# A change to a kernel

A Trainium2 kernel in Tile for eight cores. Each change is traced through the code before it is run; then its result is given, and at the end why.

## The inputs

From the reference program:

~~~python
D_MODEL = 1024
BATCH = 1
SEQ = 512
DEPTH = 1
HEAD_DIM = 64
N_Q_HEADS = D_MODEL // HEAD_DIM
N_KV_HEADS = N_Q_HEADS // 4
D_CONV = D_MODEL
CONV_WIDTH = 3
WINDOW = 128
BLOCK = 128
D_FF = ((8 * D_MODEL // 3 + 127) // 128) * 128
EPS = 1e-6
SPLITS = [D_CONV, D_CONV, D_CONV,
          N_Q_HEADS * HEAD_DIM, N_KV_HEADS * HEAD_DIM, N_KV_HEADS * HEAD_DIM,
          D_MODEL, D_MODEL]
D_IN = sum(SPLITS)
kernel_name = "hybrid_gated_conv_swa_encoder_block"
_drawn_inputs = setup_float32
def setup_float32(seed: int = 0) -> dict:
    key = jax.random.key(0)
    ks = jax.random.split(key, 16)
    nrm = jax.random.normal
    f32 = jnp.float32
    L, D = DEPTH, D_MODEL
    return {
        "x": nrm(ks[0], (BATCH, SEQ, D), f32),
        "c": nrm(ks[1], (BATCH, D), f32),
        "w_ada": nrm(ks[2], (L, D, 6 * D), f32) * (0.5 * D ** -0.5),
        "b_ada": nrm(ks[3], (L, 6 * D), f32) * 0.01,
        "norm1_gain": 1.0 + 0.02 * nrm(ks[4], (L, D), f32),
        "w_in": nrm(ks[5], (L, D, D_IN), f32) * D ** -0.5,
        "conv_w": nrm(ks[6], (L, CONV_WIDTH, D_CONV), f32) * CONV_WIDTH ** -0.5,
        "q_gain": 1.0 + 0.02 * nrm(ks[7], (L, HEAD_DIM), f32),
        "k_gain": 1.0 + 0.02 * nrm(ks[8], (L, HEAD_DIM), f32),
        "sink": 0.5 * nrm(ks[9], (L, N_Q_HEADS), f32),
        "w_o": nrm(ks[10], (L, D, D), f32) * D ** -0.5,
        "norm2_gain": 1.0 + 0.02 * nrm(ks[11], (L, D), f32),
        "w_up": nrm(ks[12], (L, D, 2 * D_FF), f32) * D ** -0.5,
        "ffn_conv_w": nrm(ks[13], (L, CONV_WIDTH, D_FF), f32) * CONV_WIDTH ** -0.5,
        "ffn_conv_b": 0.01 * nrm(ks[14], (L, D_FF), f32),
        "w_down": nrm(ks[15], (L, D_FF, D), f32) * D_FF ** -0.5,
    }
def setup_float32(seed=0):
    import zlib
    import numpy as np
    out = dict(_drawn_inputs(seed))
    spreads = {}
    factors = {'b_ada': 4.606,
     'norm1_gain': 7.692,
     'q_gain': 200.0,
     'k_gain': 200.0,
     'sink': 8.0,
     'norm2_gain': 64.0,
     'ffn_conv_b': 200.0}
    for name, (base, spread) in spreads.items():
        noise = np.random.default_rng([zlib.crc32(name.encode()), seed]).standard_normal(out[name].shape)
        drawn = base * np.exp(spread * noise) if base else spread * noise
        out[name] = __import__('jax').numpy.asarray(drawn.astype(out[name].dtype))
    for name, factor in factors.items():
        out[name] = (out[name] * factor).astype(out[name].dtype)
    return out
def setup_inputs():
    return {k: jnp.asarray(v).astype(jnp.bfloat16) for k, v in setup_float32(0).items()}
~~~

## The kernel

This version passes the check below.

~~~python
import numpy as np
import ml_dtypes
from concourse import mybir
import concourse.bass as bass
from concourse.libnrt import PhysicalAddress
from concourse.replica_groups import logical_to_physical_core_id
from concourse.kernels.custom_comms.operand import get_peer_info
ALL = ("core_a", "core_b", "hbm")
def input_shard_spec():
    return {
        "x": (None, ALL, None),
        "c": (None, ALL),
        "w_ada": (None, ALL, None),
        "conv_w": (None, None, ALL),
        "sink": (None, ALL),
        "ffn_conv_w": (None, None, ALL),
        "ffn_conv_b": (None, ALL),
    }
def kernel(tc, ins, outs):
    nc = tc.nc
    bf = mybir.dt.bfloat16
    f32 = mybir.dt.float32
    A = mybir.AluOpType
    F = mybir.ActivationFunctionType
    EPS = 1e-6
    G8 = [list(range(8))]
    x, w_ada, w_in = ins["x"][0], ins["w_ada"][0], ins["w_in"][0]
    w_o, w_up, w_down = ins["w_o"][0], ins["w_up"][0], ins["w_down"][0]
    out = outs[0][0]
    q = np.arange(128)[:, None]
    j = np.arange(384)[None, :]
    dist = np.abs(q + 128 - j)
    nd = np.where(dist <= 128, -dist.astype(np.float32), np.float32(-1e32))
    sel = np.zeros((128, 128), np.float32)
    sel[0:64, 0:64] = sel[0:64, 64:128] = np.eye(64)
    cst_d = nc.inline_tensor(np.concatenate([np.eye(128, dtype=np.float32), sel, nd], 1)[:, 128:].astype(ml_dtypes.bfloat16), name="cst")
    slopes = (2.0 ** (-8.0 * np.arange(1, 17) / 16)).astype(np.float32).reshape(8, 2)
    half = np.repeat([[1.0, 0.0], [0.0, 1.0]], 4, axis=0).astype(np.float32)
    sl_d = nc.inline_tensor(np.concatenate([slopes, half], 1), name="slopes")
    def after(inst, dep):
        tc.add_manual_dep(inst.ins, dep.ins.name,
                          mybir.DependencyInfo(mybir.DependencyClass.Sync, mybir.DependencyReason.DATA),
                          reason="keep the DMA queues free for the exchange")
    with tc.sbuf_pool(name="sb", bufs=1) as P, tc.psum_pool(name="ps", bufs=1) as PS, \
            tc.sbuf_pool(name="wk", bufs=2) as W:
        def bank(tag, shape=(128, 512), dt=f32):
            return PS.tile(list(shape), dt, name=tag, tag=tag, bufs={"mm": 3, "sc": 2, "pT": 1, "oT": 1, "sm": 1}[tag])
        xg = [P.tile([128, 8, 128], bf, name=f"xg{i}") for i in range(4)]
        mod1 = P.tile([128, 8, 16], f32, name="mod1")
        mod2 = P.tile([128, 8, 32], f32, name="mod2")
        zr = P.tile([128, 8, 128], bf, name="zr")
        hp = [P.tile([128, 8, 128], bf, name=f"hp{i}") for i in range(4)]
        sqr = P.tile([128, 8, 128], bf, name="sqr")
        actr = [P.tile([128, 8, 128], bf, name=f"actr{i}") for i in range(3)]
        fing = [P.tile([128, 8, 256], bf, name=f"fing{i}") for i in range(2)]
        xo = P.tile([128, 512], bf, name="xo")
        bufs = xg + [xo, mod1, mod2, zr, sqr] + hp + actr + fing
        with tc.collective(replica_groups=G8, sems=18, shared_outs=[b[:] for b in bufs]) as cc, \
                tc.manual_schedule():
            sem = iter(cc.sems)
            def send(dst, src, how, pattern):
                s = next(sem)
                inc = cc.remote_dma_broadcast_einops(dst[:], src, remote_sem=s, **{how: pattern})
                trig = cc.last_trigger
                cc.wait_inc(s, inc, acquire=[dst[:]])
                return trig
            def peer(arm, rank):
                phys = logical_to_physical_core_id(arm.logical - arm.logical % 8 + rank, arm.node_id_4)
                return PhysicalAddress.from_phys(phys, node_id=arm.node_id_4)
            def send_to_0(dst, src):
                s = next(sem)
                for arm in tc.SwitchCoreId([mybir.EngineType.Pool], n=128):
                    rank = arm.logical % 8
                    to = get_peer_info(arm.pa, peer(arm, 0))
                    cc.remote_dma(dst[:, rank, :], src, remote_sem=s, pid=to.peer_pid, routing_id=to.peer_routing_id,
                                  dma_engine_mask=to.peer_dma_mask)
                    if rank == 0:
                        inc = sum(get_peer_info(peer(arm, r), arm.pa).peer_dma_mask.bit_count() for r in range(8))
                        cc.wait_inc(s, inc, acquire=[dst[:]])
            def send_residual():
                s = next(sem)
                for arm in tc.SwitchCoreId([mybir.EngineType.Pool], n=128):
                    rank = arm.logical % 8
                    p0 = (rank % 2) * 64
                    for d in range(2):
                        to = get_peer_info(arm.pa, peer(arm, d * 4 + rank // 2))
                        cc.remote_dma(xo[p0:p0 + 64, :], xs[:, d * 512:d * 512 + 512], remote_sem=s, pid=to.peer_pid,
                                      routing_id=to.peer_routing_id, dma_engine_mask=to.peer_dma_mask)
                    g = rank % 4
                    inc = sum(get_peer_info(peer(arm, r), arm.pa).peer_dma_mask.bit_count() for r in (2 * g, 2 * g + 1))
                    cc.wait_inc(s, inc, acquire=[xo[:]])
            ld = nc.sync.dma_start
            gd = nc.gpsimd.dma_start
            cT = P.tile([128, 1], bf, name="cT")
            prN = P.tile([24, 128], bf, name="prN")
            prQ = P.tile([8, 128], bf, name="prQ")
            prB = P.tile([64, 128], bf, name="prB")
            cst = P.tile([128, 512], bf, name="cst_sb")
            sel2, negd = cst[0:64, 0:128], cst[:, 128:512]
            ident = P.tile([128, 128], bf, name="ident")
            wada1 = P.tile([128, 2048], bf, name="wada1")
            xs = P.tile([64, 1024], bf, name="xs")
            SEC = {"q": 3072, "cc": 1024, "cu": 2048, "cb": 0, "ga": 4608, "gb": 5632}
            win = {}
            wkv = P.tile([128, 8, 2, 64], bf, name="w_kv")
            def load_win(nm):
                win[nm] = P.tile([128, 8, 128], bf, name="w_" + nm)
                return ld(out=win[nm][:], in_=w_in[:, bass.ds(pid * 128 + SEC[nm], 128)].rearrange("(k p) c -> p k c", p=128))
            sd = nc.scalar.dma_start
            sd(out=wada1[:, 0:1024], in_=w_ada[:, 0:1024])
            nc.scalar.preload_act_table_set("natural_log_exp_and_others")
            ld(out=xs[:], in_=x)
            ld(out=cT[:], in_=ins["c"].rearrange("o p -> p o"))
            sd(out=wada1[:, 1024:2048], in_=w_ada[:, 1024:2048])
            nc.vector.memset(prB[:], 0.0)
            nc.vector.memset(ident[:], 0.0)
            gd(out=prN[8:24, :], in_=ins["b_ada"][0, 0:2048].rearrange("(k p) -> k p", p=128))
            gd(out=prN[0:8, :], in_=ins["norm1_gain"][0].rearrange("(k p) -> k p", p=128))
            nc.gpsimd.affine_select(out=ident[:], in_=ident[:], pattern=[[-1, 128]], compare_op=A.not_equal, fill=1.0, base=0, channel_multiplier=1)
            pid = nc.sync.partition_id()
            win["q"] = P.tile([128, 8, 128], bf, name="w_q")
            def load_q(i):
                return ld(out=win["q"][:, 4 * i:4 * i + 4, :], in_=w_in[i * 512:(i + 1) * 512, bass.ds(pid * 128 + SEC["q"], 128)].rearrange("(k p) c -> p k c", p=128))
            load_q(0)
            kvo = (pid // 2) * 64
            def load_kv(i):
                for r in range(2):
                    d = ld(out=wkv[:, 4 * i:4 * i + 4, r, :], in_=w_in[i * 512:(i + 1) * 512, bass.ds(kvo + 4096 + 256 * r, 64)].rearrange("(k p) c -> p k c", p=128))
                return d
            load_kv(0)
            sinkb = P.tile([128, 2], bf, name="sinkb")
            slp = P.tile([128, 4], f32, name="slp")
            for i, nm in enumerate(("q_gain", "k_gain")):
                gd(out=prQ[i:i + 1, :].rearrange("p (h c) -> p h c", h=2), in_=ins[nm][0:1, :].unsqueeze(1).to_broadcast([1, 2, 64]))
            gd(out=prQ[2:5, :], in_=ins["conv_w"][0])
            gd(out=sinkb[:], in_=ins["sink"][0:1, :].to_broadcast([128, 2]))
            eps = P.tile([128, 1], f32, name="eps")
            nc.vector.memset(eps[:], EPS)
            ones = P.tile([128, 512], bf, name="ones")
            nc.vector.memset(ones[:], 1.0)
            oblk = P.tile([128, 128], bf, name="oblk")
            nc.vector.memset(oblk[:], 0.0)
            nc.vector.memset(oblk[0:64, 0:64], 1.0)
            nc.vector.memset(oblk[64:128, 64:128], 1.0)
            wps = bank("sm")
            for _ in range(7):
                nc.tensor.matmul(wps[:], lhsT=ones[:, 0:128], rhs=ones[:], start=True, stop=True)
            def warm(k, tag="sm"):
                wps = bank(tag)
                for _ in range(k):
                    nc.tensor.matmul(wps[:], lhsT=ones[:, 0:128], rhs=ones[:], start=True, stop=True)
            def matvec(wt, n, bada, name, tag="sc"):
                ps = bank(tag)
                for jj in range(n):
                    nc.tensor.matmul(ps[:, jj:jj + 1], lhsT=wt[:, jj * 128:(jj + 1) * 128], rhs=cact[:], start=True, stop=True)
                ms = P.tile([128, n], f32, name=name)
                return ms, nc.vector.scalar_tensor_tensor(ms[:], bada, 0.125, ps[:, 0:n], op0=A.mult, op1=A.add)
            ce = P.tile([128, 1], f32, name="ce")
            cact = P.tile([128, 1], bf, name="cact")
            sqs = P.tile([64, 1024], bf, name="sqs")
            ss = P.tile([64, 3], f32, name="ss")
            nc.scalar.activation(sqs[:, 0:512], xs[:, 0:512], F.Square, accum_out=ss[:, 0:1])
            nc.vector.tensor_tensor_reduce(sqs[:, 512:1024], xs[:, 512:1024], xs[:, 512:1024], 1.0 / 1024, EPS, A.mult, A.add, ss[:, 1:2])
            nc.scalar.activation(ss[:, 2:3], ss[:, 0:1], F.Ln, scale=1.0 / 1024, bias=ss[:, 1:2])
            nc.scalar.activation(ce[:], cT[:], F.Exp, scale=-1.0)
            nc.vector.tensor_scalar(ce[:], ce[:], 1.0, None, op0=A.add)
            nc.vector.reciprocal(ce[:], ce[:])
            nc.scalar.activation(ss[:, 2:3], ss[:, 2:3], F.Exp, scale=-0.5)
            dgx = P.tile([64, 64], bf, name="dgx")
            nc.vector.tensor_scalar(dgx[:], ident[0:64, 0:64], ss[:, 2:3], None, op0=A.mult)
            nc.vector.tensor_tensor(cact[:], ce[:], cT[:], op=A.mult)
            xl = P.tile([128, 4, 128], bf, name="xl")
            for i in range(4):
                tp = bank(("mm", "mm", "mm", "oT")[i], (128, 2, 64))
                for k in range(2):
                    nc.tensor.matmul(tp[:, k, :], lhsT=xs[:, (2 * i + k) * 128:(2 * i + k + 1) * 128], rhs=dgx[:], start=True, stop=True)
                if i % 2 == 0:
                    nc.vector.tensor_copy(xl[:, i, :], tp[:].rearrange("p k t -> p (k t)"))
                else:
                    xl_op = nc.scalar.copy(xl[:, i, :], tp[:].rearrange("p k t -> p (k t)"))
            pn = bank("sc", (128, 32), bf)
            nc.tensor.transpose(pn[:, 0:24], prN[:], ident[0:24, 0:24])
            prNT = P.tile([128, 24], f32, name="prNT")
            nc.vector.tensor_copy(prNT[:], pn[:, 0:24])
            ms1, ms1_op = matvec(wada1, 16, prNT[:, 8:24], "ms1")
            ms1_op = nc.vector.scalar_tensor_tensor(ms1[:, 8:16], ms1[:, 8:16], 0.125, prNT[:, 0:8], op0=A.add, op1=A.mult)
            send(xg[0], xl[:, 0, :], "repeat", "R p f -> S p R f")
            send(mod1, ms1[:], "repeat", "R p f -> S p R f")
            for i in range(1, 4):
                send(xg[i], xl[:, i, :], "repeat", "R p f -> S p R f")
            for jj in range(3):
                n = 128 if jj < 2 else 96
                sd(out=prB[12 + 3 * jj:15 + 3 * jj, 0:n], in_=ins["ffn_conv_w"][0, :, 128 * jj:128 * jj + n])
            sd(out=prB[21:23, :], in_=ins["ffn_conv_b"][0, 0:256].rearrange("(k p) -> k p", p=128))
            sd(out=prB[23:24, 0:96], in_=ins["ffn_conv_b"][0:1, 256:352])
            send_residual()
            warm(8)
            m1 = P.tile([128, 16], f32, name="m1")
            nc.vector.tensor_reduce(m1[:], mod1[:].rearrange("p r j -> p j r"), axis=mybir.AxisListType.X, op=A.add)
            hT = P.tile([128, 8, 512], bf, name="hT")
            for k in range(8):
                o = hT[:, k, :].rearrange("p (r t) -> p r t", r=8)
                i_ = xg[k // 2][:, :, (k % 2) * 64:(k % 2) * 64 + 64]
                if k % 2 == 1:
                    nc.scalar.activation(o, i_, F.Identity, scale=m1[:, 8 + k:9 + k], bias=m1[:, k:k + 1])
                else:
                    nc.vector.tensor_scalar(o, i_, m1[:, 8 + k:9 + k], m1[:, k:k + 1], op0=A.mult, op1=A.add)
            after(load_kv(1), xl_op)
            after(load_q(1), ms1_op)
            ld(out=slp[:], in_=sl_d[bass.ds(pid, 1), :].to_broadcast([128, 4]))
            ld(out=prB[0:8, :], in_=ins["norm2_gain"][0].rearrange("(k p) -> k p", p=128))
            ld(out=prB[32:64, :], in_=ins["b_ada"][0, 2048:6144].rearrange("(k p) -> k p", p=128))
            ld(out=cst[:], in_=cst_d[:, :])
            load_win("gb")
            for nm in ("cc", "cu", "ga", "cb"):
                load_win(nm)
            chunks = []
            def ldq(out, in_, gate_op=None):
                d = ld(out=out, in_=in_)
                if len(chunks) > 2:
                    after(d, chunks[-3])
                if gate_op is not None:
                    after(d, gate_op)
                chunks.append(d)
            wada2 = P.tile([128, 4096], bf, name="wada2")
            for i in range(2):
                ldq(wada2[:, i * 2048:(i + 1) * 2048], w_ada[:, 2048 + i * 2048:4096 + i * 2048])
            half_c = (pid // 4) * 512
            wo = P.tile([128, 8, 512], bf, name="wo")
            for i in range(2):
                ldq(wo[:, 4 * i:4 * i + 4, :], w_o[i * 512:(i + 1) * 512, bass.ds(half_c, 512)].rearrange("(k p) c -> p k c", p=128))
            wua = P.tile([128, 8, 352], bf, name="wua")
            wug = P.tile([128, 8, 352], bf, name="wug")
            for wt, o in ((wua, 0), (wug, 2816)):
                for i in range(2):
                    ldq(wt[:, 4 * i:4 * i + 4, :], w_up[i * 512:(i + 1) * 512, bass.ds(pid * 352 + o, 352)].rearrange("(k p) c -> p k c", p=128))
            wd = [P.tile([128, 8, 512], bf, name=f"wd{i}") for i in range(3)]
            wdv = w_down.rearrange("(r f) c -> f r c", r=8)
            def load_wd(i, gate_op=None):
                jj, r = i // 4, 2 * (i % 4)
                n = 128 if jj < 2 else 96
                ldq(wd[jj][:n, r:r + 2, :], wdv[jj * 128:jj * 128 + n, r:r + 2, bass.ds(half_c, 512)], gate_op)
            for i in range(3):
                load_wd(i)
            def proj_mm(ps, lhs, ks=range(8)):
                for k in ks:
                    nc.tensor.matmul(ps[:], lhsT=lhs(k), rhs=hT[:, k, :], start=(k == 0), stop=(k == 7))
            def wl(nm):
                return lambda k: win[nm][:, k, :]
            qps = bank("mm")
            kps = bank("mm")
            kvl = lambda k: wkv[:, k, :, :]
            for i in range(2):
                proj_mm(qps, wl("q"), range(2 * i, 2 * i + 2))
                proj_mm(kps, kvl, range(2 * i, 2 * i + 2))
            proj_mm(kps, kvl, range(4, 8))
            ppq = bank("pT", (128, 32), bf)
            nc.tensor.transpose(ppq[:, 0:5], prQ[0:5, :], ident[0:5, 0:5])
            kvs = P.tile([128, 512], bf, name="kvs")
            nc.vector.tensor_copy(kvs[:], kps[:])
            sqk = W.tile([128, 512], bf, name="sqt")
            nc.vector.tensor_tensor(sqk[0:64, :], kvs[0:64, :], kvs[0:64, :], op=A.mult)
            prQT = P.tile([128, 5], f32, name="prQT")
            nc.vector.tensor_copy(prQT[:], ppq[:, 0:5])
            cwf = prQT[:, 2:5]
            nsink = P.tile([128, 2], f32, name="nsink")
            nc.vector.tensor_scalar(nsink[:], sinkb[:], -1.0, None, op0=A.mult)
            qkg = P.tile([128, 1], f32, name="qkg")
            nc.vector.scalar_tensor_tensor(qkg[:], prQT[:, 0:1], 0.125, prQT[:, 1:2], op0=A.mult, op1=A.mult)
            bias = P.tile([128, 2, 384], f32, name="bias")
            for h in range(2):
                nc.vector.tensor_scalar(bias[:, h, :], negd, slp[:, h:h + 1], None, op0=A.mult)
            sbs = {}
            for n in range(3):
                w = 384 if n else 256
                sbs[n] = P.tile([128, 2, 385], f32, name=f"sbs{n}")
                nc.gpsimd.tensor_copy(sbs[n][:, :, w], nsink[:])
            sbs[3] = sbs[0]
            proj_mm(qps, wl("q"), range(4, 8))
            sqq = W.tile([128, 512], bf, name="sqt")
            nc.scalar.activation(sqq[:], qps[:], F.Square)
            kss = bank("sc")
            nc.tensor.matmul(kss[:], lhsT=ones[0:64, 0:128], rhs=sqk[0:64, :], start=True, stop=True)
            kd = bank("sc")
            nc.tensor.matmul(kd[:], lhsT=sel2, rhs=kvs[0:64, :], start=True, stop=True)
            vps = bank("pT", (128, 4, 64), bf)
            for t in range(4):
                nc.tensor.transpose(vps[:, t, :], kvs[64:128, t * 128:(t + 1) * 128], ident[64:128, 64:128])
            gbp = bank("mm")
            proj_mm(gbp, wl("gb"), range(0, 3))
            def rstd(pss):
                r = W.tile([128, 512], f32, name="rqk")
                nc.scalar.activation(r[:], pss[:], F.Ln, scale=1.0 / 64, bias=eps[:])
                nc.scalar.activation(r[:], r[:], F.Exp, scale=-0.5)
                return r
            rk = rstd(kss)
            vt = P.tile([128, 4, 64], bf, name="vt")
            nc.vector.tensor_copy(vt[:], vps[:])
            kn = P.tile([128, 512], bf, name="kn")
            nc.vector.tensor_tensor(kn[:], kd[:], rk[:], op=A.mult)
            qss = bank("sc")
            nc.tensor.matmul(qss[:], lhsT=oblk[:], rhs=sqq[:], start=True, stop=True)
            proj_mm(gbp, wl("gb"), range(3, 8))
            rq = rstd(qss)
            nc.scalar.preload_act_table(F.Tanh)
            qn = P.tile([128, 512], bf, name="qn")
            nc.vector.scalar_tensor_tensor(qn[:], qps[:], qkg[:], rq[:], op0=A.mult, op1=A.mult)
            st = {}
            def scores(n):
                k0, k1 = max(0, n - 1), min(3, n + 1)
                nk = k1 - k0 + 1
                w = nk * 128
                off = (k0 - (n - 1)) * 128
                m = W.tile([128, 2], f32, name="m")
                den = W.tile([128, 2], f32, name="den")
                p = W.tile([128, 2, 386], bf, name="p")
                for h in range(2):
                    sc = bank("sc")
                    nc.tensor.matmul(sc[:, 0:w], lhsT=qn[64 * h:64 * h + 64, n * 128:(n + 1) * 128],
                                     rhs=kn[64 * h:64 * h + 64, k0 * 128:k0 * 128 + w], start=True, stop=True)
                    nc.vector.tensor_tensor_reduce(sbs[n][:, h, 0:w], sc[:, 0:w], bias[:, h, off:off + w], -1.0,
                                                   nsink[:, h:h + 1], A.add, A.min, m[:, h:h + 1])
                st[n] = (k0, nk, p, den, m)
            def exps(n):
                k0, nk, p, den, m = st[n]
                w = nk * 128
                for h in range(2):
                    nc.scalar.activation(p[:, h, 0:w + 1], sbs[n][:, h, 0:w + 1], F.Exp, scale=-1.0, bias=m[:, h:h + 1], accum_out=den[:, h:h + 1])
            def pscale(n):
                k0, nk, p, den, m = st[n]
                nc.vector.reciprocal(den[:], den[:])
                for h in range(2):
                    nc.vector.tensor_scalar(p[:, h, 0:nk * 128], p[:, h, 0:nk * 128], den[:, h:h + 1], None, op0=A.mult)
            def ptrans(n):
                k0, nk, p, den, m = st[n]
                pT = bank("pT", (128, 2, 3, 128), bf)
                pTs = W.tile([128, 2, 3, 128], bf, name="pTs")
                for h in range(2):
                    for kb in range(nk):
                        nc.tensor.transpose(pT[:, h, kb, :], p[:, h, kb * 128:(kb + 1) * 128], ident[:])
                st[n] = (k0, nk, pTs, pT)
            def pcopy(n):
                k0, nk, pTs, pT = st[n]
                nc.scalar.copy(pTs[:, :, 0:nk, :], pT[:, :, 0:nk, :])
            z = P.tile([128, 2, 512], bf, name="z")
            z1 = P.tile([128, 512], f32, name="z1")
            z2 = P.tile([128, 512], f32, name="z2")
            tb = P.tile([128, 512], f32, name="tb")
            def pv(n):
                k0, nk, pTs, _ = st[n]
                oT = bank("oT", (128, 128))
                for h in range(2):
                    for kb in range(nk):
                        nc.tensor.matmul(oT[64 * h:64 * h + 64, :], lhsT=vt[:, k0 + kb, :],
                                         rhs=pTs[:, h, kb, :], start=(kb == 0), stop=(kb == nk - 1))
                st[n] = oT
            def gate(n):
                sl = slice(n * 128, (n + 1) * 128)
                nc.vector.scalar_tensor_tensor(z2[:, sl], tb[:, sl], 1.0, st[n][:], op0=A.add, op1=A.mult)
            nc.scalar.activation(tb[:], gbp[:], F.Tanh, scale=0.5)
            ccp, cup, gap, cbp = bank("mm"), None, None, None
            proj_mm(ccp, wl("cc"), range(0, 2))
            ppb = bank("sm", (128, 64), bf)
            nc.tensor.transpose(ppb[:], prB[:], ident[0:64, 0:64])
            scores(0)
            exps(0)
            prBT = P.tile([128, 64], f32, name="prBT")
            nc.vector.tensor_copy(prBT[:], ppb[:])
            g2n = P.tile([128, 4], f32, name="g2n")
            nc.vector.tensor_scalar(g2n[:], prBT[:, 0:4], slp[:, 2:3], None, op0=A.mult)
            nc.vector.scalar_tensor_tensor(g2n[:], prBT[:, 4:8], slp[:, 3:4], g2n[:], op0=A.mult, op1=A.add)
            fcw = lambda n, tap, jj: prBT[0:n, 12 + 3 * jj + tap:13 + 3 * jj + tap]
            fcb = lambda n, jj: prBT[0:n, 21 + jj:22 + jj]
            proj_mm(ccp, wl("cc"), range(2, 6))
            scores(1)
            exps(1)
            proj_mm(ccp, wl("cc"), range(6, 8))
            pscale(0)
            cup = bank("mm")
            proj_mm(cup, wl("cu"), range(0, 3))
            scores(2)
            ptrans(0)
            pcopy(0)
            exps(2)
            ccs = P.tile([128, 512], f32, name="ccs")
            nc.scalar.copy(ccs[:], ccp[:])
            proj_mm(cup, wl("cu"), range(3, 6))
            pscale(1)
            pv(0)
            scores(3)
            proj_mm(cup, wl("cu"), range(6, 8))
            ptrans(1)
            pcopy(1)
            exps(3)
            gate(0)
            pscale(2)
            ms2, _ = matvec(wada2, 32, prBT[:, 32:64], "ms2", "sm")
            t_m2 = send(mod2, ms2[:], "repeat", "R p f -> S p R f")
            gap = bank("mm")
            proj_mm(gap, wl("ga"), range(0, 3))
            pv(1)
            ptrans(2)
            u = P.tile([128, 512], f32, name="u")
            nc.vector.tensor_tensor(u[:], cup[:], ccs[:], op=A.mult)
            cv = P.tile([128, 512], f32, name="cv")
            nc.scalar.activation(cv[:], u[:], F.Copy, scale=cwf[:, 1:2])
            pcopy(2)
            gate(1)
            pscale(3)
            xop = bank("sm", (128, 4, 128), bf)
            for k in range(4):
                nc.tensor.transpose(xop[:, k, :], xo[:, k * 128:(k + 1) * 128], ident[:])
            proj_mm(gap, wl("ga"), range(3, 8))
            pv(2)
            ptrans(3)
            nc.vector.scalar_tensor_tensor(cv[:, 1:512], u[:, 0:511], cwf[:, 0:1], cv[:, 1:512], op0=A.mult, op1=A.add)
            nc.vector.scalar_tensor_tensor(cv[:, 0:511], u[:, 1:512], cwf[:, 2:3], cv[:, 0:511], op0=A.mult, op1=A.add)
            gate(2)
            ta = P.tile([128, 512], f32, name="ta")
            nc.scalar.activation(ta[:], gap[:], F.Tanh, scale=0.5)
            pcopy(3)
            xoT = P.tile([128, 4, 128], f32, name="xoT", tag="w_q")
            nc.scalar.copy(xoT[:], xop[:])
            wv_ = P.tile([128, 512], f32, name="wv_", tag="ccs")
            nc.vector.scalar_tensor_tensor(wv_[:], ta[:], 1.0, cv[:], op0=A.add, op1=A.mult)
            m2t = P.tile([128, 32], f32, name="m2t")
            nc.vector.tensor_reduce(m2t[:], mod2[:].rearrange("p r j -> p j r"), axis=mybir.AxisListType.X, op=A.add)
            m2 = m2t[:]
            sh2 = P.tile([128, 8], bf, name="sh2")
            nc.vector.tensor_copy(sh2[:], m2[:, 8:16])
            cbs = []
            zsl = (slice(0, 256), slice(256, 416), slice(416, 512))
            for i in range(3):
                cbp = bank("mm", (128, zsl[i].stop - zsl[i].start))
                for k in range(8):
                    nc.tensor.matmul(cbp[:], lhsT=win["cb"][:, k, :], rhs=hT[:, k, zsl[i]], start=(k == 0), stop=(k == 7))
                    if i == 0 and k == 5:
                        pv(3)
                        gate(3)
                cbs.append(cbp)
            NB = [128, 128, 96]
            shp = bank("sm")
            for gi, wt in ((0, wua), (1, wug)):
                for jj in range(3):
                    n = NB[jj]
                    for k in range(8):
                        nc.tensor.matmul(shp[0:n, gi * 3 + jj:gi * 3 + jj + 1], lhsT=wt[:, k, jj * 128:jj * 128 + n], rhs=sh2[:, k:k + 1],
                                         start=(k == 0), stop=(k == 7))
            warm(5, "sc")
            for i in range(3):
                sl = zsl[i]
                nc.vector.tensor_tensor(z1[:, sl], cbs[i][:], wv_[:, sl], op=A.mult)
                nc.vector.tensor_tensor(z[:, 0, sl], z1[:, sl], z2[:, sl], op=A.add)
                if i < 2:
                    nc.scalar.copy(z[:, 1, sl], z[:, 0, sl])
                else:
                    nc.vector.tensor_copy(z[:, 1, sl], z[:, 0, sl])
            t_z = send(zr, z[:].rearrange("p d (g t) -> p (d g) t", g=4), "rearrange", "R p S t -> S p R t")
            nc.scalar.preload_act_table_set("natural_log_exp_and_others")
            m2h = m2.rearrange("p (s h b) -> p s h b", s=4, h=2)
            mo = P.tile([128, 4, 4], f32, name="mo")
            nc.vector.tensor_scalar(mo[:], m2h[:, :, 0, :], slp[:, 2:3], None, op0=A.mult)
            nc.vector.scalar_tensor_tensor(mo[:], m2h[:, :, 1, :], slp[:, 3:4], mo[:], op0=A.mult, op1=A.add)
            g1h = P.tile([128, 4], f32, name="g1h")
            nc.vector.tensor_scalar(g1h[:], mo[:, 0, :], 0.5, None, op0=A.mult)
            a2 = P.tile([128, 4], f32, name="a2")
            nc.vector.scalar_tensor_tensor(a2[:], mo[:, 2, :], 1.0, g2n[:], op0=A.add, op1=A.mult)
            g1a = P.tile([128, 4], f32, name="g1a")
            nc.vector.tensor_tensor(g1a[:], g1h[:], a2[:], op=A.mult)
            xoa = P.tile([128, 4, 128], f32, name="xoa", tag="w_kv")
            nc.gpsimd.tensor_tensor(xoa[:], xoT[:], a2[:].unsqueeze(2).to_broadcast([128, 4, 128]), op=A.mult)
            x1 = P.tile([128, 4, 128], f32, name="x1", tag="w_gb")
            sq1 = P.tile([128, 4, 128], f32, name="sq1")
            sqb = P.tile([128, 128], bf, name="sqb")
            yps = []
            for b in range(4):
                yp = bank(("mm", "mm", "mm", "pT")[b], (128, 128))
                for r in range(8):
                    nc.tensor.matmul(yp[:], lhsT=wo[:, r, b * 128:(b + 1) * 128], rhs=zr[:, r, :], start=(r == 0), stop=(r == 7))
                hs = P.tile([128, 128], bf, name=f"hs{b}")
                nc.vector.scalar_tensor_tensor(hs[:], yp[:], g1a[:, b:b + 1], xoa[:, b, :], op0=A.mult, op1=A.add)
                send(hp[b], hs[:], "repeat", "R p t -> S p R t")
                nc.vector.scalar_tensor_tensor(x1[:, b, :], yp[:], g1h[:, b:b + 1], xoT[:, b, :], op0=A.mult, op1=A.add)
                nc.scalar.activation(sq1[:, b, :], x1[:, b, :], F.Square)
                if b > 1:
                    nc.vector.tensor_tensor(sq1[:, 0, :], sq1[:, 0, :], sq1[:, b - 1, :], op=A.add)
            nc.vector.tensor_tensor(sqb[:], sq1[:, 0, :], sq1[:, 3, :], op=A.add)
            t_sq = send(sqr, sqb[:], "repeat", "R p t -> S p R t")
            for i in range(3, 12):
                load_wd(i, t_sq)
            shb = P.tile([128, 6], f32, name="shb")
            for c0, c1, n in ((0, 2, 128), (2, 3, 96), (3, 5, 128), (5, 6, 96)):
                nc.vector.tensor_copy(shb[0:n, c0:c1], shp[0:n, c0:c1])
            bt = P.tile([128, 3], f32, name="bt")
            am = [P.tile([128, 514], f32 if jj else bf, name=f"am{jj}", ) for jj in range(3)]
            dg = P.tile([128, 3, 128], bf, name="dg")
            for tap in range(3):
                nc.gpsimd.tensor_scalar(dg[:, tap, :], ident[:], fcw(128, tap, 0), None, op0=A.mult)
            for jj in range(3):
                n = NB[jj]
                nc.vector.tensor_tensor(bt[0:n, jj:jj + 1], fcw(n, 0, jj), fcw(n, 1, jj), op=A.add)
                nc.vector.tensor_tensor(bt[0:n, jj:jj + 1], bt[0:n, jj:jj + 1], fcw(n, 2, jj), op=A.add)
                nc.vector.tensor_tensor(bt[0:n, jj:jj + 1], bt[0:n, jj:jj + 1], shb[0:n, jj:jj + 1], op=A.mult)
                nc.vector.tensor_tensor(bt[0:n, jj:jj + 1], bt[0:n, jj:jj + 1], fcb(n, jj), op=A.add)
                nc.vector.tensor_scalar(am[jj][0:n, 0:1], shb[0:n, jj:jj + 1], -1.0, None, op0=A.mult)
                nc.vector.tensor_scalar(am[jj][0:n, 513:514], shb[0:n, jj:jj + 1], -1.0, None, op0=A.mult)
            NB = [128, 128, 96]
            KS = (0, 4, 1, 5, 2, 6, 3, 7)
            def up_mm(ps, wt, jj, ks):
                n = NB[jj]
                for k in ks:
                    nc.tensor.matmul(ps[0:n, :], lhsT=wt[:, k, jj * 128:jj * 128 + n], rhs=hp[k % 4][:, 4 * (k // 4):4 * (k // 4) + 4, :],
                                     start=(k == KS[0]), stop=(k == KS[-1]))
            r2f = P.tile([128, 512], f32, name="r2f")
            r2b = P.tile([128, 512], bf, name="r2b")
            hps = P.tile([128, 8, 512], bf, name="hps")
            def scale(k, eng):
                eng.tensor_tensor(hps[:, k, :], hp[k % 4][:, 4 * (k // 4):4 * (k // 4) + 4, :].rearrange("p g t -> p (g t)"), r2b[:], op=A.mult)
            def gate_mm(ps, jj, ks):
                n = NB[jj]
                for k in ks:
                    nc.tensor.matmul(ps[0:n, :], lhsT=wug[:, k, jj * 128:jj * 128 + n], rhs=hps[:, k, :],
                                     start=(k == KS[0]), stop=(k == KS[-1]))
            gl, at = {}, {}
            def a_mul(ps, jj):
                n = NB[jj]
                nc.vector.tensor_tensor(am[jj][0:n, 1:513], ps[0:n, :], r2f[0:n, :], op=A.mult)
            ats, t2s = {}, {}
            def a_tap(jj, dve=False):
                n = NB[jj]
                ats[jj] = P.tile([128, 512], f32, name=f"at{jj}", tag=("z1", "z2", "ta")[jj])
                nc.scalar.activation(ats[jj][0:n, :], am[jj][0:n, 1:513], F.Identity, scale=fcw(n, 1, jj), bias=bt[0:n, jj:jj + 1])
                if dve:
                    return
                t2s[jj] = P.tile([128, 512], f32, name=f"t2{jj}", tag=("w_cc", "w_cu", "w_ga")[jj])
                nc.scalar.activation(t2s[jj][0:n, :], am[jj][0:n, 2:514], F.Copy, scale=fcw(n, 2, jj))
                nc.gpsimd.tensor_tensor(ats[jj][0:n, :], ats[jj][0:n, :], t2s[jj][0:n, :], op=A.add)
            def a_tap2(jj):
                n = NB[jj]
                nc.vector.scalar_tensor_tensor(ats[jj][0:n, :], am[jj][0:n, 2:514], fcw(n, 2, jj), ats[jj][0:n, :], op0=A.mult, op1=A.add)
            def a_gelu(jj):
                n = NB[jj]
                nc.vector.scalar_tensor_tensor(ats[jj][0:n, :], am[jj][0:n, 0:512], fcw(n, 0, jj), ats[jj][0:n, :], op0=A.mult, op1=A.add)
                gl[jj] = P.tile([128, 512], f32, name=f"gl{jj}", tag=("u", "cv", "tb")[jj])
                nc.scalar.activation(gl[jj][0:n, :], ats[jj][0:n, :], F.Gelu_apprx_tanh)
            act = [P.tile([128, 2, 512], bf, name=f"act{i}") for i in range(3)]
            nc.gpsimd.memset(act[2][96:128, :, :], 0.0)
            def g_post(ps, jj):
                n = NB[jj]
                nc.vector.scalar_tensor_tensor(act[jj][0:n, 0, :], ps[0:n, :], shb[0:n, 3 + jj:4 + jj], gl[jj][0:n, :], op0=A.add, op1=A.mult)
                nc.vector.tensor_copy(act[jj][0:n, 1, :], act[jj][0:n, 0, :])
                return send(actr[jj], act[jj][:].rearrange("p d (g t) -> p (d g) t", g=4), "rearrange", "R p S t -> S p R t")
            ap = [bank("mm") for _ in range(3)]
            for i in range(4):
                for jj in range(3):
                    up_mm(ap[jj], wua, jj, KS[2 * i:2 * i + 2])
                if i == 1:
                    ssp = bank("oT")
                    for d in range(2):
                        nc.tensor.matmul(ssp[:], lhsT=ones[:, 0:128], rhs=sqr[:, 4 * d:4 * d + 4, :], start=(d == 0), stop=(d == 1))
                    nc.scalar.activation(r2f[:], ssp[:], F.Ln, scale=1.0 / 1024, bias=eps[:])
                    nc.scalar.activation(r2b[:], r2f[:], F.Exp, scale=-0.5)
                    nc.scalar.activation(r2f[:], r2f[:], F.Exp, scale=-0.5)
                    nc.scalar.preload_act_table(F.Gelu_apprx_tanh)
            g0, g1 = bank("sc"), bank("sc")
            for k in (3, 7):
                scale(k, nc.gpsimd)
            for k in (0, 4, 1, 5):
                scale(k, nc.vector)
            a_mul(ap[0], 0)
            for k in (2, 6):
                scale(k, nc.vector)
            gate_mm(g0, 0, KS[0:5])
            a_mul(ap[1], 1)
            a_tap(1, True)
            a_mul(ap[2], 2)
            a_tap2(1)
            cps = bank("oT")
            for tap in range(3):
                nc.tensor.matmul(cps[:], lhsT=dg[:, tap, :], rhs=am[0][:, tap:tap + 512], start=(tap == 0), stop=(tap == 2))
            gl[0] = P.tile([128, 512], f32, name="gl0", tag="u")
            nc.scalar.activation(gl[0][:], cps[:], F.Gelu_apprx_tanh, bias=bt[:, 0:1])
            gate_mm(g0, 0, KS[5:8])
            gate_mm(g1, 1, KS)
            a_tap(2)
            g_post(g0, 0)
            a_gelu(1)
            a_gelu(2)
            g_post(g1, 1)
            g2p = bank("mm")
            gate_mm(g2p, 2, KS)
            g_post(g2p, 2)
            x2 = P.tile([128, 4, 128], bf, name="x2")
            dps = [bank(tag, (128, 128)) for tag in ("mm", "mm", "oT", "sm")]
            def down(jj, b):
                n = NB[jj]
                for r in range(8):
                    nc.tensor.matmul(dps[b][:], lhsT=wd[jj][0:n, r, b * 128:(b + 1) * 128], rhs=actr[jj][0:n, r, :],
                                     start=(jj == 0 and r == 0), stop=(jj == 2 and r == 7))
                if jj == 2:
                    nc.vector.scalar_tensor_tensor(x2[:, b, :], dps[b][:], mo[:, 3, b:b + 1], x1[:, b, :], op0=A.mult, op1=A.add)
            def finish(i):
                fp = bank("pT", (128, 2, 128), bf)
                for b in range(2):
                    nc.tensor.transpose(fp[:, b, :], x2[:, 2 * i + b, :], ident[:])
                fin = P.tile([128, 256], bf, name=f"fin{i}")
                op = nc.vector.tensor_copy(fin[:], fp[:].rearrange("p i c -> p (i c)"))
                send_to_0(fing[i], fin[:])
                return op
            for b in range(4):
                down(0, b)
            for b in range(2):
                down(1, b)
            for b in range(2):
                down(2, b)
            down(1, 2)
            finish(0)
            down(1, 3)
            down(2, 2)
            down(2, 3)
            finish(1)
            for arm in tc.SwitchCoreId([mybir.EngineType.SP], n=128):
                if arm.logical % 8 == 0:
                    for i in range(2):
                        for d in range(2):
                            c0 = d * 512 + i * 256
                            ld(out=out[:, c0:c0 + 256].rearrange("(g t) c -> t g c", g=4), in_=fing[i][:, 4 * d:4 * d + 4, :])
~~~

## The check

Each version is built for the chip and then run in the instruction-level simulator with its race detector on. The run must end, and the outputs must be finite and agree with the reference within bounds. A version can fail by a data race, a semaphore race, a deadlock, NaN or inf, wrong values, a read of memory that it has not written, or a refusal by the build. The simulator fills memory that was never written with NaN and refuses most reads of bytes that still belong to an earlier tile. Tile gives a tile its slot at its first write; tiles of one tag take their slots in the order in which the code first writes them, while other ready work may be reordered; a deadlock over slots is found when the kernel is built. The race detector takes semaphore waits and drains, with what follows from them, as order. Queue order serves between TensorE's matmuls and transposes, except in the row-tile case below; on another engine it does not order a compute instruction's write after an earlier compute instruction's read, whatever the distance. It also counts as data races, when nothing orders them, two engines on one PSUM bank and 32-partition quadrant, reads included; two matmuls from different row tiles of one tiling mode into one bank and quadrant; and two Pool instructions in which different Q7 cores both read or both write the same 16 partitions, the cores being counted from each operand's start partition. A wait on an engine's compute instruction covers its earlier compute instructions. Most reads of SBUF or PSUM bytes last written under another tensor's name are refused, padding included.

## Change 1, to the kernel above

~~~diff
--- before.py
+++ after.py
@@ -188,11 +188,6 @@
             send(mod1, ms1[:], "repeat", "R p f -> S p R f")
             for i in range(1, 4):
                 send(xg[i], xl[:, i, :], "repeat", "R p f -> S p R f")
-            for jj in range(3):
-                n = 128 if jj < 2 else 96
-                sd(out=prB[12 + 3 * jj:15 + 3 * jj, 0:n], in_=ins["ffn_conv_w"][0, :, 128 * jj:128 * jj + n])
-            sd(out=prB[21:23, :], in_=ins["ffn_conv_b"][0, 0:256].rearrange("(k p) -> k p", p=128))
-            sd(out=prB[23:24, 0:96], in_=ins["ffn_conv_b"][0:1, 256:352])
             send_residual()
             warm(8)
             m1 = P.tile([128, 16], f32, name="m1")
@@ -212,6 +207,11 @@
             ld(out=prB[32:64, :], in_=ins["b_ada"][0, 2048:6144].rearrange("(k p) -> k p", p=128))
             ld(out=cst[:], in_=cst_d[:, :])
             load_win("gb")
+            for jj in range(3):
+                n = 128 if jj < 2 else 96
+                ld(out=prB[12 + 3 * jj:15 + 3 * jj, 0:n], in_=ins["ffn_conv_w"][0, :, 128 * jj:128 * jj + n])
+            ld(out=prB[21:23, :], in_=ins["ffn_conv_b"][0, 0:256].rearrange("(k p) -> k p", p=128))
+            ld(out=prB[23:24, 0:96], in_=ins["ffn_conv_b"][0:1, 256:352])
             for nm in ("cc", "cu", "ga", "cb"):
                 load_win(nm)
             chunks = []
~~~

### Trace

1. The diff, hunk by hunk.
 - Hunk 1 removes five DMAs issued with `sd` (the Activation queue) that fill `prB` rows 12 to 20, 21 to 22 and 23. They stood between the sends of `xg[1..3]` and `send_residual()`.
 - Hunk 2 adds the same five DMAs with `ld` (the SP queue), after `load_win("gb")` and before the `cc`, `cu`, `ga`, `cb` loads. Destinations, sources and shapes are unchanged; no tag, bank or explicit semaphore is touched.

2. Operands. For `jj` = 0, `prB[12:15, 0:128]` takes `ffn_conv_w[0, :, 0:128]`, shape 3 by 128. For `jj` = 1, `prB[15:18, 0:128]` takes columns 128:256. For `jj` = 2, `prB[18:21, 0:96]` takes columns 256:352. The shard width is 2816/8 = 352, so 256 + 96 ends exactly at the edge. `prB[21:23, :]` takes 256 values as 2 by 128, and `prB[23:24, 0:96]` takes 96. Both sides are bf16, so there is no cast; the Trainium skill ties casts to GpSimd and lets SP issue plain copies. A DMA may start at partition 12. Legal.

3. Names and scope. `n` is assigned in the loop, as before; later users assign their own `n` (`load_wd`, `a_mul`, the `NB` loops). `jj` is likewise rebound. `ld` is defined as `nc.sync.dma_start` well above. Nothing between the two places reads either name: the `m1` reduce and the `hT` loop use `k`, `o`, `i_`. Closed.

4. Who writes `prB` before the moved DMAs? `nc.vector.memset(prB[:], 0.0)` covers 64 rows and 128 columns. The moved writes overlap the memset (WAW), so Tile makes each DMA wait for it. The SP queue already does that for `prB[0:8, :]` and `prB[32:64, :]`. Row 20 and row 23, columns 96 to 127, keep zero from the memset; rows 8 to 11 and 24 to 31 also do. No NaN can come from them.

5. Who reads `prB`? The only reader is `nc.tensor.transpose(ppb[:], prB[:], ident[0:64, 0:64])`, after `scores(0)`'s preceding `proj_mm(ccp, ...)`. It is written later than the moved block in both versions, so it still sees five recorded writers. Do the waits follow the new queue? The access history supplies a wait per DMA processor; the read waits for the completion of each.
 The other DMAs to `prB` touch rows 0:8 and 32:64, disjoint from 12:24, so no overlap between in-flight writes arises.

6. Could the move close a cycle on the SP queue? Under `tc.manual_schedule()` the order on SP becomes `load_kv(1)`, `load_q(1)`, slopes, norm2, b_ada, cst, gb, five new, then cc onward. The first two are held by `after(..., xl_op)` and `after(..., ms1_op)`. `xl_op` is a ScalarE copy and `ms1_op` a VectorE op, both issued before any consumer of the moved rows and depending only on `xs`, `cT`, `wada1`, `prN`, which load earlier in the SP, Activation and Pool queues. The memset is early on VectorE.
 Does anything ahead of the moved loads wait on the transpose `ppb`? The loads of `wada2` and later come behind them; `ms2` uses `prBT` but is after. The chunk gating `after(d, chunks[-3])` looks only at earlier SP chunks. No edge points back.

7. Removed waits. The five DMAs on the Activation queue sat before the `hT` activations. Did they order anything else? For `prB` they carried only the wait on the memset for the issuing engine. The remaining ScalarE instructions read `xg`, `m1`, `qps`; none reads what the memset writes. `eps`, `ones` and `oblk` come from later VectorE memsets, whose consumers have their own dependencies. No order is lost that another instruction used.

8. Remote traffic. The `send` triggers and `send_residual` use Pool; `xs` is read by `send_residual` and loaded by SP earlier. Does the count of `cc.sems` change? `sems=18` feeds only `send`, `send_to_0` and `send_residual`; `sd` and `ld` draw none. Their order is unchanged.
 DMA completion semaphores: the Tile notes list eight DMA-HW processors, and Tile assigns the waits; the SP queue already carries dozens of such loads, so five more add no new kind of sharing.

9. Space: no tile is added or removed, and `prB` keeps its slot from the memset, its first write.

10. Weighing. The riskiest new access is the SP write to `prB[12:24]` against the VectorE memset and the TensorE transpose. It is closed by the tracked dependencies on `prB`, with the single reader written after the block. What changes is the time at which the rows arrive, not their contents. The forecast is a pass.

Verdict before the run: it passes the check (chance of passing: 95 in 100).

### Result

The version passed the check.

## Why change 1 passed

A near version read memory that it had not written, or went out of bounds:

~~~text
concourse.bass_interp.WorkerFailure: Worker process crashed during simulation: 1 (exit code 1), 2 (exit code 1), 3 (exit code 1), 4 (exit code 1), 5 (exit code 1), 6 (exit code 1), 7 (exit code 1), 8 (exit code 1)
Worker 1 raised ValueError: prB_129: access pattern [[256, 3], [1, 256]] at element offset 1536, with 2-byte elements, spans bytes [0, 512) of each partition, counted from the tensor's first byte there, but the tensor's bytes there are [0, 256). On trn2 a run past the end does not wrap into the next partition: it lands on whatever is allocated after the tensor in the same one. Keep the access inside the tensor, or allocate one tensor that covers the whole range
[cut]
~~~

From that version to this one:

~~~diff
--- before.py
+++ after.py
@@ -208,6 +208,7 @@
             ld(out=cst[:], in_=cst_d[:, :])
             load_win("gb")
-            ld(out=prB[12:18, :].rearrange("(t j) c -> t j c", t=3), in_=ins["ffn_conv_w"][0, :, 0:256].rearrange("t (j c) -> t j c", j=2))
-            ld(out=prB[18:21, 0:96], in_=ins["ffn_conv_w"][0, :, 256:352])
+            for jj in range(3):
+                n = 128 if jj < 2 else 96
+                ld(out=prB[12 + 3 * jj:15 + 3 * jj, 0:n], in_=ins["ffn_conv_w"][0, :, 128 * jj:128 * jj + n])
             ld(out=prB[21:23, :], in_=ins["ffn_conv_b"][0, 0:256].rearrange("(k p) -> k p", p=128))
             ld(out=prB[23:24, 0:96], in_=ins["ffn_conv_b"][0:1, 256:352])
@@ -369,7 +370,5 @@
             nc.vector.tensor_scalar(g2n[:], prBT[:, 0:4], slp[:, 2:3], None, op0=A.mult)
             nc.vector.scalar_tensor_tensor(g2n[:], prBT[:, 4:8], slp[:, 3:4], g2n[:], op0=A.mult, op1=A.add)
-            def fcw(n, tap, jj):
-                row = 12 + 2 * tap + jj if jj < 2 else 18 + tap
-                return prBT[0:n, row:row + 1]
+            fcw = lambda n, tap, jj: prBT[0:n, 12 + 3 * jj + tap:13 + 3 * jj + tap]
             fcb = lambda n, jj: prBT[0:n, 21 + jj:22 + jj]
             proj_mm(ccp, wl("cc"), range(2, 6))
~~~

The riskiest spot is the destination of the moved weight loads inside `prB`. Each is written as `ld(out=prB[12 + 3 * jj:15 + 3 * jj, 0:n], ...)`: three consecutive partitions through dim 0 and up to 128 columns, so at most 256 bytes of each row, never more than the tensor's whole row. The rows come out as 12 + 3·jj + tap, which is what `fcw` reads after the transpose (`prBT[0:n, 12 + 3 * jj + tap:...]`).

The near version folded two of these loads into one with `prB[12:18, :].rearrange("(t j) c -> t j c", t=3)`. Its dim 0 steps two rows and its `j` dim steps one. The message prints that view as `[[256, 3], [1, 256]]`: 256 contiguous elements, bytes [0, 512), where the tensor has [0, 256). The rule is in the message and in the Trainium skill's DMA rules: partitions come from dim 0 alone, and a later step runs on along the same partition. The per-`jj` loop avoids it.

The change of queue is safe because the `memset` of `prB` is the only earlier overlapping writer and the only reader, `nc.tensor.transpose(ppb[:], prB[:], ...)`, stands after the loads, so Tile makes both waits.

On a chip. No chip run of this version is shown, and a pass in the simulator leaves that open.

The trace in hindsight. Steps 2, 4 and 5 decided it: destinations inside `prB`, the memset before, one reader after. Step 2 tested bounds on the source columns and the legality of partition 12; that each destination row stays within 256 bytes was left implicit in its shapes.

Step 7 is false in its list: "The remaining ScalarE instructions read `xg`, `m1`, `qps`" leaves out many reads, among them `fcw(n, 1, jj)` in `a_tap`, a slice of `prBT` that comes from the moved rows through the transpose and a VectorE copy. Its next clause holds: no ScalarE instruction reads `prB` itself. The reads of `prBT` have tracked dependencies of their own, so the conclusion stands.

Two smaller slips change nothing. Step 4 names rows 20 and 23, but rows 18 and 19 keep the memset's zeros in columns 96 to 127 too. Step 6 says that `xl_op` and `ms1_op` depend "only" on four loaded tiles; both also need `ident`, which a memset and `affine_select` build early.

The pass settles the SP-queue cycle doubt of step 6 and the semaphore doubt of step 8.

To carry over. When small parameter loads into one SBUF tile are moved or regrouped, check that each destination takes its partitions from dim 0 alone and stays within the tile's row bytes, and that the only reader is still written after them.
